# A change to a kernel

A Trainium2 kernel in Tile for eight cores. Each change is traced through the code before it is run; then its result is given, and at the end why.

## The inputs

From the reference program:

~~~python
D_MODEL = 1024
BATCH = 1
SEQ = 1024
DEPTH = 1
D_CONV = D_MODEL
CONV_K = 3
HEAD_DIM = 64
N_HEADS = 16
N_KV_HEADS = 4
GROUP = N_HEADS // N_KV_HEADS
D_ATTN = N_HEADS * HEAD_DIM
D_KV = N_KV_HEADS * HEAD_DIM
WINDOW = 128
BLOCK = 128
ROT_DIM = HEAD_DIM // 4
ROPE_THETA = 500000.0
ATTN_SCALE = 1.0 / math.sqrt(HEAD_DIM)
NEG_INF = -1e30
D_FF = ((8 * D_MODEL // 3 + 255) // 256) * 256
EPS = 1e-5
IN_WIDTHS = (D_CONV, D_CONV, D_CONV, D_ATTN, D_KV, D_KV, D_MODEL, D_MODEL)
N_IN = sum(IN_WIDTHS)
SPLIT_POINTS = tuple(int(v) for v in np.cumsum(IN_WIDTHS)[:-1])
kernel_name = "hybrid_gated_conv_swa_sink_block"
_drawn_inputs = setup_float32
def setup_float32(seed: int = 0) -> dict:
    key = jax.random.key(0)
    ks = jax.random.split(key, 13)
    f32 = jnp.float32
    def w(k, shape, fan_in):
        return jax.random.normal(k, shape, f32) * (fan_in ** -0.5)
    def gain(k, shape):
        return 1.0 + 0.05 * jax.random.normal(k, shape, f32)
    return {
        "x": jax.random.normal(ks[0], (BATCH, SEQ, D_MODEL), f32),
        "g_mix": gain(ks[1], (DEPTH, D_MODEL)),
        "w_in": w(ks[2], (DEPTH, D_MODEL, N_IN), D_MODEL),
        "conv_w": w(ks[3], (DEPTH, CONV_K, D_CONV), CONV_K),
        "attn_sinks": 0.5 * jax.random.normal(ks[4], (DEPTH, N_HEADS), f32),
        "w_conv_out": w(ks[5], (DEPTH, D_CONV, D_MODEL), D_CONV),
        "w_attn_out": w(ks[6], (DEPTH, D_ATTN, D_MODEL), D_ATTN),
        "w_o": w(ks[7], (DEPTH, D_MODEL, D_MODEL), D_MODEL),
        "g_ffn": gain(ks[8], (DEPTH, D_MODEL)),
        "w_gate_up": w(ks[9], (DEPTH, D_MODEL, 2 * D_FF), D_MODEL),
        "w_down": w(ks[10], (DEPTH, D_FF, D_MODEL), D_FF),
        "g_final": gain(ks[11], (D_MODEL,)),
    }
def setup_float32(seed=0):
    import zlib
    import numpy as np
    out = dict(_drawn_inputs(seed))
    spreads = {}
    factors = {'attn_sinks': 8.0}
    for name, (base, spread) in spreads.items():
        noise = np.random.default_rng([zlib.crc32(name.encode()), seed]).standard_normal(out[name].shape)
        drawn = base * np.exp(spread * noise) if base else spread * noise
        out[name] = __import__('jax').numpy.asarray(drawn.astype(out[name].dtype))
    for name, factor in factors.items():
        out[name] = (out[name] * factor).astype(out[name].dtype)
    return out
def setup_inputs():
    return {k: jnp.asarray(v).astype(jnp.bfloat16) for k, v in setup_float32(0).items()}
~~~

## The kernel

This version passes the check below.

~~~python
import math
import numpy as np
import ml_dtypes
from concourse import mybir, bass
from concourse.libnrt import (
    PhysicalAddress,
    get_dma_mask_from_physical,
    logical_to_physical_core_id,
)
AF = mybir.ActivationFunctionType
ALU = mybir.AluOpType
BF = mybir.dt.bfloat16
F32 = mybir.dt.float32
EPS = 1e-5
DFF = 2816
HF = DFF // 2
NT = HF // 128
def input_shard_spec():
    return {}
def _tables():
    cst0 = np.zeros((128, 384), np.float32)
    cst0[:, 256:384] = np.roll(np.eye(128), 64, axis=1)
    cst0[:, 0:128] = np.eye(128)
    for b in (0, 64):
        for i in range(8):
            cst0[b + 8 + i, 128 + b + i] = -1.0
            cst0[b + i, 128 + b + 8 + i] = 1.0
    cst1 = np.zeros((8, 128, 1288), np.float32)
    inv = 500000.0 ** (-np.arange(0, 16, 2, dtype=np.float32) / 16)
    q = np.arange(128)[:, None]
    j = np.arange(256)[None, :]
    rel = q + 128 - j
    ok = (rel >= 0) & (rel < 128)
    for c in range(8):
        g = c // 2
        pos = np.arange(384, dtype=np.float32) + (256 * g - 128)
        pos = np.maximum(pos, 0)
        ang = pos[None, :] * inv[:, None]
        cst1[c, :, 0:384] = 1.0
        for b in (0, 64):
            cst1[c, b : b + 8, 0:384] = np.cos(ang)
            cst1[c, b + 8 : b + 16, 0:384] = np.cos(ang)
            cst1[c, b : b + 8, 384:768] = np.sin(ang)
            cst1[c, b + 8 : b + 16, 384:768] = np.sin(ang)
        okA = ok & ((j >= 128) | (g > 0))
        cst1[c, :, 768:1024] = np.where(okA, 0.0, -1e30)
        cst1[c, :, 1024:1280] = np.where(ok, 0.0, -1e30)
        cst1[c, :, 1280:1288] = 1.0 if g > 0 else 0.0
    bf = ml_dtypes.bfloat16
    return cst0.astype(bf), cst1.reshape(8 * 128, 1288).astype(bf)
def kernel(tc, ins, outs):
    nc = tc.nc
    out = outs[0]
    cst0_np, cst1_np = _tables()
    cst0_d = nc.inline_tensor(cst0_np, name="cst0_tab")
    cst1_d = nc.inline_tensor(cst1_np, name="cst1_tab")
    pid = nc.sync.partition_id()
    h = pid % 2
    row0 = (pid // 2) * 256
    SYNC = mybir.DependencyInfo(mybir.DependencyClass.Sync, mybir.DependencyReason.DATA)
    loads = []
    DEPTH = 2
    def load(dst, src):
        d = nc.sync.dma_start(out=dst, in_=src)
        if len(loads) >= DEPTH:
            tc.add_manual_dep(d.ins, loads[-DEPTH].ins.name, SYNC, reason="queue depth")
        loads.append(d)
        return d
    import contextlib
    with contextlib.ExitStack() as st:
        pool = st.enter_context(tc.sbuf_pool(name="sb", bufs=1))
        rot = st.enter_context(tc.sbuf_pool(name="rot", bufs=2))
        w8p = st.enter_context(tc.sbuf_pool(name="w8p", bufs=11))
        psp = st.enter_context(tc.tile_pool(name="ps", bufs=8, space=bass.MemoryType.PSUM))
        def ps(dtype=F32):
            n = 512 if dtype == F32 else 1024
            return psp.tile([128, n], dtype, name="pst", tag="ps")
        def sb(shape, dtype=BF, name=None):
            return pool.tile(shape, dtype, name=name)
        def w8(shape):
            return w8p.tile(shape, BF, name="w8", tag="w8")
        attF = sb([128, 8, 128], name="attF")
        cyF = sb([128, 8, 128], name="cyF")
        gcF = sb([128, 8, 128], name="gcF")
        gaF = sb([128, 8, 128], name="gaF")
        xp = sb([128, 8, 128], name="xp")
        rsp = sb([128, 128], F32, name="rsp")
        rz = sb([128, 1024], name="rz")
        outF = sb([128, 8, 1024], name="outF")
        ones = sb([128, 8], name="ones")
        nc.gpsimd.memset(ones[:], 1.0)
        onesf = sb([128, 128], F32, name="onesf")
        nc.gpsimd.memset(onesf[:], 1.0)
        sq = sb([128, 8, 128], name="sq")
        zz = sq[:, 0:4, :].rearrange("p a b -> p (a b)")
        nc.vector.memset(zz, 0.0)
        za = sb([128, 1], F32, name="za")
        nc.scalar.activation(za[:], zz[:, 0:1], AF.Exp)
        pw = ps()
        for _ in range(8):
            nc.tensor.matmul(pw[:], lhsT=zz[:, 0:128], rhs=zz, start=True, stop=True)
        nhalf = sb([128, 128], F32, name="nhalf")
        nc.gpsimd.memset(nhalf[:], -0.5)
        cst0 = sb([128, 384], name="cst0")
        nc.scalar.dma_start(out=cst0[:], in_=cst0_d[:, :])
        ident = cst0[:, 0:128]
        perm = cst0[:, 128:256]
        swap = cst0[:, 256:384]
        gfin = sb([128, 1024], name="gfin")
        nc.scalar.dma_start(out=gfin[:], in_=ins["g_final"][:].partition_broadcast(128))
        vec = sb([16, 128], name="vec")
        vecc = sb([12, 128], name="vecc")
        nc.scalar.dma_start(out=vec[0:8, :], in_=ins["g_mix"][0].rearrange("(a b) -> a b", b=128))
        nc.scalar.dma_start(out=vec[8:16, :], in_=ins["g_ffn"][0].rearrange("(a b) -> a b", b=128))
        X = ins["x"][0]
        xA = sb([128, 1024], name="xA")
        xB = sb([128, 1024], name="xB")
        xH = sb([128, 1024], name="xH")
        load(xA[:], X[bass.ds(row0, 128), :])
        load(xB[:], X[bass.ds(row0 + 128, 128), :])
        for k in range(3):
            nc.sync.dma_start(
                out=vecc[4 * k : 4 + 4 * k, :],
                in_=ins["conv_w"][0][k, bass.ds(h * 512, 512)].rearrange("(a b) -> a b", b=128),
            )
        W = ins["w_in"][0].rearrange("(k p) n -> p k n", p=128)
        def seg(name, off, size, pieces):
            t = w8([128, 8, size]) if size == 512 else sb([128, 8, size], name=name)
            w = size // pieces
            def go(i):
                load(t[:, :, i * w : (i + 1) * w], W[:, :, bass.ds(h * size + (off + i * w), w)])
            return t, go
        wq, go_q = seg("wq", 3072, 512, 1)
        wk, go_k = seg("wk", 4096, 128, 1)
        wv, go_v = seg("wv", 4352, 128, 1)
        wcx, go_cx = seg("wcx", 2048, 512, 2)
        wcc, go_cc = seg("wcc", 1024, 512, 2)
        wcb, go_cb = seg("wcb", 0, 512, 2)
        wgc, go_gc = seg("wgc", 4608, 512, 2)
        wga, go_ga = seg("wga", 5632, 512, 2)
        for k0 in (0, 4):
            load(wq[:, k0 : k0 + 4, :], W[:, k0 : k0 + 4, bass.ds(h * 512 + 3072, 512)])
        load(xH[:], X[bass.ds((row0 + 896) % 1024, 128), :])
        go_k(0)
        go_v(0)
        cst1 = sb([128, 1288], name="cst1")
        load(cst1[:], cst1_d[bass.ds(pid * 128, 128), :])
        sinkb = sb([128, 8], name="sinkb")
        nc.sync.dma_start(
            out=sinkb[:], in_=ins["attn_sinks"][0, bass.ds(h * 8, 8)].partition_broadcast(128)
        )
        for i in range(2):
            go_cx(i)
            go_cc(i)
            go_cb(i)
        for i in range(2):
            go_gc(i)
        for i in range(2):
            go_ga(i)
        def mid_w(name):
            src = ins[name][0].rearrange("(k p) n -> p k n", p=128)
            res = []
            for half in range(2):
                t = w8([128, 4, 1024])
                for e in range(2):
                    k0 = half * 4 + e * 2
                    load(t[:, 2 * e : 2 * e + 2, :], src[:, k0 : k0 + 2, :])
                res.append(t)
            return lambda k, lo, n: res[k // 4][:, k % 4, lo : lo + n]
        Wc = mid_w("w_conv_out")
        Wa = mid_w("w_attn_out")
        xO = sb([128, 1024], name="xO")
        load(xO[:], X[bass.ds(pid * 128, 128), :])
        Wo = mid_w("w_o")
        GU = ins["w_gate_up"][0].rearrange("(k p) n -> p k n", p=128)
        gus = [[], []]
        for c0, w in ((0, 512), (512, 512), (1024, 384)):
            ts = [w8([128, 8, w]) for _ in range(2)]
            for lo in range(0, w, 256):
                n = min(256, w - lo)
                for e in range(2):
                    load(ts[e][:, :, lo : lo + n], GU[:, :, bass.ds(h * HF + (e * DFF + c0 + lo), n)])
            for e in range(2):
                gus[e].append(ts[e])
        Wg = lambda k, i: gus[0][i // 4][:, k, (i % 4) * 128 : (i % 4) * 128 + 128]
        Wu = lambda k, i: gus[1][i // 4][:, k, (i % 4) * 128 : (i % 4) * 128 + 128]
        wd_s = ins["w_down"][0]
        wds = []
        late = []
        for i0, n in ((0, 4), (4, 4), (8, 3)):
            t = w8([128, n, 1024])
            for e in range(0, n, 2):
                m = min(2, n - e)
                late.append(load(
                    t[:, e : e + m, :],
                    wd_s[bass.ds(h * HF + (i0 + e) * 128, m * 128), :].rearrange("(k p) n -> p k n", p=128),
                ))
            wds.append(t)
        Wd = lambda i, c: wds[i // 4][:, i % 4, c * 512 : (c + 1) * 512]
        pt = ps(BF)
        nc.tensor.transpose(pt[:, 0:16], vec[:, :], ident[0:16, 0:16])
        gv = sb([128, 16], F32, name="gv")
        nc.vector.tensor_copy(gv[:], pt[:, 0:16])
        hT = sb([128, 8, 384], name="hT")
        rstd = {}
        def rms(n, xt):
            ms = sb([128, 1], F32, name=f"ms{n}")
            junk = rot.tile([128, 1024], BF, name="junk", bufs=1)
            if n == 1:
                nc.vector.tensor_tensor_reduce(
                    out=junk[:], in0=xt[:], in1=xt[:], scale=1.0 / 1024, scalar=0.0,
                    op0=ALU.mult, op1=ALU.add, accum_out=ms[:],
                )
            else:
                nc.scalar.activation(junk[:], xt[:], AF.Square, scale=1.0 / 32, accum_out=ms[:])
            rs = sb([128, 1], F32, name=f"rs{n}")
            nc.gpsimd.tensor_scalar(ms[:], ms[:], EPS, None, op0=ALU.add)
            nc.gpsimd.tensor_tensor(rs[:], ms[:], nhalf[:, 0:1], op=ALU.pow)
            dg = sb([128, 128], name=f"dg{n}")
            nc.vector.tensor_scalar(dg[:], ident, rs[:], None, op0=ALU.mult)
            rstd[n] = dg
        def turn(n, xt, col):
            dg = rstd[n]
            for hf in range(2):
                p = ps()
                pv = p[:].rearrange("p (a b) -> p a b", b=128)
                for kk in range(4):
                    k = hf * 4 + kk
                    nc.tensor.matmul(
                        pv[:, kk, :], lhsT=xt[:, k * 128 : (k + 1) * 128], rhs=dg[:],
                        start=True, stop=True,
                    )
                if hf == 0:
                    nc.vector.tensor_tensor(
                        hT[:, 0:4, col : col + 128], pv,
                        gv[:, 0:4].unsqueeze(2).to_broadcast([128, 4, 128]), op=ALU.mult,
                    )
                else:
                    for kk in range(4):
                        nc.scalar.mul(hT[:, 4 + kk, col : col + 128], pv[:, kk, :], gv[:, 4 + kk : 5 + kk])
        rms(0, xA)
        rms(1, xB)
        turn(0, xA, 128)
        turn(1, xB, 256)
        qr = sb([128, 4, 256], name="qr")
        kr = sb([128, 384], name="kr")
        vb = sb([128, 3, 128], name="vb")
        C = cst1[:, 0:384]
        S = cst1[:, 384:768]
        def rope(dst, src, lo, n):
            p2 = ps()
            nc.tensor.matmul(p2[:, 0:n], lhsT=perm, rhs=src, start=True, stop=True)
            t2 = rot.tile([128, 384], BF, name="ropet")
            nc.vector.tensor_tensor(t2[:, 0:n], p2[:, 0:n], S[:, lo : lo + n], op=ALU.mult)
            nc.vector.tensor_tensor(dst, src, C[:, lo : lo + n], op=ALU.mult)
            nc.vector.tensor_tensor(dst, dst, t2[:, 0:n], op=ALU.add)
        qbs = []
        for j in range(4):
            p = ps()
            for k in range(8):
                nc.tensor.matmul(
                    p[:, 0:256],
                    lhsT=wq[:, k, j * 128 : (j + 1) * 128],
                    rhs=hT[:, k, 128:384], start=(k == 0), stop=(k == 7),
                )
            qb = sb([128, 256], name=f"qb{j}")
            nc.scalar.copy(qb[:], p[:, 0:256])
            qbs.append(qb)
            if j == 0:
                rms(2, xH)
            if j == 2:
                turn(2, xH, 0)
        p = ps()
        for k in range(8):
            nc.tensor.matmul(p[:, 0:384], lhsT=wk[:, k, :], rhs=hT[:, k, :], start=(k == 0), stop=(k == 7))
        kb = sb([128, 384], name="kb")
        nc.scalar.mul(kb[:], p[:, 0:384], 0.125)
        p = ps()
        for r in range(3):
            for k in range(8):
                nc.tensor.matmul(
                    p[:, r * 128 : (r + 1) * 128], lhsT=hT[:, k, r * 128 : (r + 1) * 128],
                    rhs=wv[:, k, :], start=(k == 0), stop=(k == 7),
                )
        nc.scalar.mul(vb[:].rearrange("p a b -> p (a b)"), p[:, 0:384], 0.5)
        rope(kr[:], kb[:], 0, 384)
        for j in range(4):
            rope(qr[:, j, :], qbs[j][:], 128, 256)
        pt = ps(BF)
        nc.tensor.transpose(pt[:, 0:12], vecc[:, :], ident[0:12, 0:12])
        cvw = sb([128, 12], F32, name="cvw")
        nc.vector.tensor_copy(cvw[:], pt[:, 0:12])
        ks = sb([128, 384], name="ks")
        p = ps()
        nc.tensor.matmul(p[:, 0:384], lhsT=swap, rhs=kr[:], start=True, stop=True)
        nc.scalar.copy(ks[:], p[:, 0:384])
        sinkf = sb([128, 8], F32, name="sinkf")
        nc.vector.tensor_copy(sinkf[:], sinkb[:])
        flag = sb([128, 1], F32, name="flag")
        nc.vector.tensor_copy(flag[:], cst1[:, 1280:1281])
        att = sb([128, 2, 4, 128], name="att")
        cy = sb([128, 2, 4, 128], name="cy")
        gcs = sb([128, 2, 4, 128], name="gcs")
        gas = sb([128, 2, 4, 128], name="gas")
        def attn_scores(j):
            mx = rot.tile([128, 4], F32, name="mx", bufs=4)
            res = []
            for e in range(2):
                p = ps()
                lo = 64 * e
                for b in range(2):
                    nc.tensor.matmul(
                        p[:, b * 256 : (b + 1) * 256],
                        lhsT=qr[lo : lo + 64, j, b * 128 : (b + 1) * 128],
                        rhs=(kr if e == j // 2 else ks)[lo : lo + 64, b * 128 : b * 128 + 256],
                        start=True, stop=True,
                    )
                tt = rot.tile([128, 2, 256], F32, name="tt", bufs=3)
                sk = sinkf[:, 2 * j + e : 2 * j + e + 1]
                for b in range(2):
                    nc.vector.tensor_tensor_reduce(
                        out=tt[:, b, :], in0=p[:, b * 256 : (b + 1) * 256],
                        in1=cst1[:, 768 + 256 * b : 1024 + 256 * b], scale=1.0, scalar=sk,
                        op0=ALU.add, op1=ALU.max, accum_out=mx[:, 2 * e + b : 2 * e + b + 1],
                    )
                res.append(tt)
            ngm = rot.tile([128, 4], F32, name="ngm", bufs=4)
            nc.vector.tensor_scalar(ngm[:], mx[:], -1.0, None, op0=ALU.mult)
            es = rot.tile([128, 4], F32, name="es", bufs=4)
            nc.vector.tensor_tensor(
                es[:].rearrange("p (e b) -> p e b", e=2),
                ngm[:].rearrange("p (e b) -> p e b", e=2),
                sinkf[:, 2 * j : 2 * j + 2].unsqueeze(2).to_broadcast([128, 2, 2]),
                op=ALU.add,
            )
            pr = rot.tile([128, 4, 256], BF, name="pr", bufs=4)
            sm = rot.tile([128, 4], F32, name="sm", bufs=4)
            for e in range(2):
                for b in range(2):
                    i = 2 * e + b
                    nc.scalar.activation(
                        pr[:, i, :], res[e][:, b, :], AF.Exp, bias=ngm[:, i : i + 1], scale=1.0,
                        accum_out=sm[:, i : i + 1],
                    )
            nc.scalar.activation(es[:], es[:], AF.Exp)
            nc.vector.tensor_tensor(sm[:], sm[:], es[:], op=ALU.add)
            nc.vector.reciprocal(sm[:], sm[:])
            for i in range(4):
                if i % 2:
                    nc.scalar.mul(pr[:, i, :], pr[:, i, :], sm[:, i : i + 1])
                else:
                    nc.vector.tensor_scalar(pr[:, i, :], pr[:, i, :], sm[:, i : i + 1], None, op0=ALU.mult)
            return pr
        def attn_turn(pr):
            p = ps(BF)
            for i in range(4):
                for kb_ in range(2):
                    n = 2 * i + kb_
                    nc.tensor.transpose(
                        p[:, n * 128 : (n + 1) * 128], pr[:, i, kb_ * 128 : (kb_ + 1) * 128], ident
                    )
            pT = rot.tile([128, 8, 128], BF, name="pT")
            nc.vector.tensor_copy(pT[:].rearrange("p a b -> p (a b)"), p[:])
            return pT
        def attn_out(j, pT):
            o = ps()
            for e in range(2):
                lo = 64 * e
                for b in range(2):
                    for kb_ in range(2):
                        nc.tensor.matmul(
                            o[lo : lo + 64, b * 128 : (b + 1) * 128],
                            lhsT=vb[:, b + kb_, 64 * (j // 2) : 64 * (j // 2) + 64],
                            rhs=pT[:, 4 * e + 2 * b + kb_, :],
                            start=(kb_ == 0), stop=(kb_ == 1),
                        )
            nc.scalar.copy(att[:, :, j, :], o[:, 0:256].rearrange("p (b r) -> p b r", b=2))
        def conv(t):
            cs = slice(t * 128, (t + 1) * 128)
            pcx, pcc, pcb = ps(), ps(), ps()
            for w, p, lo in ((wcx, pcx, 126), (wcc, pcc, 126), (wcb, pcb, 128)):
                for k in range(8):
                    nc.tensor.matmul(
                        p[:, 0 : 384 - lo], lhsT=w[:, k, cs], rhs=hT[:, k, lo:384],
                        start=(k == 0), stop=(k == 7),
                    )
            cxs = rot.tile([128, 258], BF, name="cxs")
            nc.scalar.copy(cxs[:], pcx[:, 0:258])
            u = rot.tile([128, 258], BF, name="u")
            nc.vector.tensor_tensor(u[:], pcc[:, 0:258], cxs[:], op=ALU.mult)
            nc.vector.tensor_scalar(u[:, 0:2], u[:, 0:2], flag[:], None, op0=ALU.mult)
            y = rot.tile([128, 256], BF, name="y")
            wc = lambda i: cvw[:, 4 * i + t : 1 + 4 * i + t]
            nc.vector.tensor_scalar(y[:], u[:, 0:256], wc(0), None, op0=ALU.mult)
            nc.vector.scalar_tensor_tensor(y[:], in0=u[:, 1:257], scalar=wc(1), in1=y[:], op0=ALU.mult, op1=ALU.add)
            nc.vector.scalar_tensor_tensor(y[:], in0=u[:, 2:258], scalar=wc(2), in1=y[:], op0=ALU.mult, op1=ALU.add)
            nc.vector.scalar_tensor_tensor(
                cy[:, :, t, :], in0=pcb[:, 0:256].rearrange("p (b r) -> p b r", b=2), scalar=0.5,
                in1=y[:].rearrange("p (b r) -> p b r", b=2), op0=ALU.mult, op1=ALU.mult,
            )
        def gates(w, dst, t):
            if True:
                p = ps()
                for e in range(2):
                    for k in range(8):
                        nc.tensor.matmul(
                            p[:, e * 256 : (e + 1) * 256], lhsT=w[:, k, (t + e) * 128 : (t + e + 1) * 128],
                            rhs=hT[:, k, 128:384], start=(k == 0), stop=(k == 7),
                        )
                nc.scalar.activation(
                    dst[:, :, t : t + 2, :], p[:].rearrange("p (t b r) -> p b t r", t=2, b=2), AF.Tanh, scale=0.5
                )
        G8 = [list(range(8))]
        shared = [attF[:], cyF[:], gcF[:], gaF[:], xp[:], rsp[:], rz[:], outF[:]]
        with tc.collective(replica_groups=G8, shared_outs=shared, sems=8) as cc:
            def arms():
                for arm in tc.SwitchCoreId([mybir.EngineType.Pool], n=128):
                    ph = int(arm) % 128
                    yield ph, ph % 2, PhysicalAddress.from_phys(ph), PhysicalAddress.from_phys(ph ^ 1)
            def spread(src, dst, sem):
                for ph, hh, me, peer in arms():
                    for b, to in ((1 - hh, peer), (hh, me)):
                        cc.remote_dma(
                            dst[:, 4 * hh : 4 * hh + 4, :].rearrange("p a b -> p (a b)"),
                            src[:, b].rearrange("p a b -> p (a b)"),
                            remote_sem=cc.sems[sem], pid=to.pnc, routing_id=to.rid, dma_engine_mask=0xFFFF,
                        )
                cc.wait_inc(cc.sems[sem], 32, acquire=[dst[:]])
            def to_peer(src, dst, sem):
                for ph, hh, me, peer in arms():
                    cc.remote_dma(
                        dst, src, remote_sem=cc.sems[sem], pid=peer.pnc, routing_id=peer.rid, dma_engine_mask=0xFFFF
                    )
                cc.wait_inc(cc.sems[sem], 16, acquire=[dst])
            S0 = attn_scores(0)
            conv(0)
            S1 = attn_scores(1)
            conv(1)
            S2 = attn_scores(2)
            conv(2)
            T0 = attn_turn(S0)
            S3 = attn_scores(3)
            conv(3)
            attn_out(0, T0)
            T1 = attn_turn(S1)
            spread(cy, cyF, 1)
            gates(wgc, gcs, 0)
            attn_out(1, T1)
            T2 = attn_turn(S2)
            gates(wgc, gcs, 2)
            spread(gcs, gcF, 2)
            attn_out(2, T2)
            T3 = attn_turn(S3)
            gates(wga, gas, 0)
            attn_out(3, T3)
            spread(att, attF, 0)
            gates(wga, gas, 2)
            spread(gas, gaF, 3)
            nc.scalar.activation(za[:], za[:], AF.Silu)
            mg = [sb([128, 4, 128], name=f"mg{b}") for b in range(2)]
            def proj(w, src):
                res = []
                for b in range(2):
                    p = ps()
                    for oo in range(4):
                        o = b * 4 + oo
                        for k in range(8):
                            nc.tensor.matmul(
                                p[:, oo * 128 : (oo + 1) * 128], lhsT=w(k, o * 128, 128),
                                rhs=src[:, k, :], start=(k == 0), stop=(k == 7),
                            )
                    res.append(p)
                return res
            pc = proj(Wc, cyF)
            m1 = []
            for b in range(2):
                m = sb([128, 512], name=f"m1{b}")
                nc.vector.scalar_tensor_tensor(
                    m[:], in0=gcF[:, 4 * b : 4 * b + 4, :].rearrange("p a b -> p (a b)"), scalar=1.0,
                    in1=pc[b][:], op0=ALU.add, op1=ALU.mult,
                )
                m1.append(m)
            pa = proj(Wa, attF)
            for b in range(2):
                m2 = rot.tile([128, 512], BF, name="m2")
                nc.vector.scalar_tensor_tensor(
                    m2[:], in0=gaF[:, 4 * b : 4 * b + 4, :].rearrange("p a b -> p (a b)"), scalar=1.0,
                    in1=pa[b][:], op0=ALU.add, op1=ALU.mult,
                )
                nc.vector.tensor_tensor(
                    mg[b][:].rearrange("p a b -> p (a b)"), m1[b][:], m2[:], op=ALU.add
                )
            px = [ps(), ps()]
            for half in range(2):
                for b in range(2):
                    for oo in range(4):
                        o = b * 4 + oo
                        reg = px[b][:, oo * 128 : (oo + 1) * 128]
                        if half == 0:
                            nc.tensor.matmul(
                                reg, lhsT=xO[:, o * 128 : (o + 1) * 128], rhs=ident, start=(oo == 0), stop=False,
                            )
                        for kk in range(4):
                            nc.tensor.matmul(
                                reg, lhsT=Wo(half * 4 + kk, o * 128, 128), rhs=mg[half][:, kk, :],
                                start=False, stop=(half == 1 and oo == 3 and kk == 3),
                            )
            xo = sb([128, 8, 128], name="xo")
            x2T = sb([128, 8, 128], name="x2T")
            for b in range(2):
                for e in range(2):
                    o = b * 4 + e * 2
                    src = px[b][:, e * 256 : (e + 1) * 256].rearrange("p (a b) -> p a b", a=2)
                    nc.vector.tensor_tensor(
                        xo[:, o : o + 2, :], src,
                        gv[:, 8 + o : 10 + o].unsqueeze(2).to_broadcast([128, 2, 128]), op=ALU.mult,
                    )
                nc.scalar.activation(
                    sq[:, b * 4 : b * 4 + 4, :].rearrange("p a b -> p (a b)"), px[b][:], AF.Square, scale=1.0 / 32
                )
            to_peer(xo[:].rearrange("p a b -> p (a b)"), xp[:].rearrange("p a b -> p (a b)"), 4)
            for b in range(2):
                nc.scalar.copy(x2T[:, b * 4 : b * 4 + 4, :].rearrange("p a b -> p (a b)"), px[b][:])
            rsB = sb([128, 256], F32, name="rsB")
            rc = sb([128, 1], F32, name="rc")
            dgo = sb([128, 128], F32, name="dgo")
            def stats():
                p = ps()
                for k in range(8):
                    nc.tensor.matmul(p[:, 0:1], lhsT=sq[:, k, :], rhs=ones[:, 0:1], start=(k == 0), stop=(k == 7))
                nc.vector.tensor_scalar(rc[:], p[:, 0:1], EPS, None, op0=ALU.add)
                nc.gpsimd.tensor_tensor(rc[:], rc[:], nhalf[:, 0:1], op=ALU.pow)
                nc.vector.tensor_scalar(dgo[:], ident, rc[:], None, op0=ALU.mult)
            def stats2():
                p = ps()
                nc.tensor.matmul(p[:, 0:128], lhsT=onesf[:], rhs=dgo[:], start=True, stop=True)
                nc.vector.tensor_copy(rsB[:, 0:128], p[:, 0:128])
                to_peer(rsB[:, 0:128], rsp[:], 5)
                nc.vector.tensor_copy(rsB[:, 128:256], rsp[:])
            aT = []
            def ffn_mm(i, p, rhs, col):
                for e, w in enumerate((Wg, Wu)):
                    for k in range(8):
                        nc.tensor.matmul(
                            p[:, e * 256 + col : e * 256 + col + 128], lhsT=w(k, i),
                            rhs=rhs[:, k, :], start=(k == 0), stop=(k == 7),
                        )
            def ffn_act(i, p):
                t = rot.tile([128, 2, 256], BF, name="fft", bufs=3)
                nc.vector.tensor_tensor(
                    t[:], p[:].rearrange("p (e r) -> p e r", e=2),
                    rsB[:].unsqueeze(1).to_broadcast([128, 2, 256]), op=ALU.mult,
                )
                s = rot.tile([128, 256], BF, name="ffs", bufs=3)
                nc.scalar.activation(s[:], t[:, 0, :], AF.Silu)
                a = sb([128, 256], name=f"aT{i}")
                nc.vector.tensor_tensor(a[:], s[:], t[:, 1, :], op=ALU.mult)
                aT.append(a)
            AHEAD = 3
            pf = []
            for i in range(AHEAD):
                p = ps()
                pf.append(p)
                ffn_mm(i, p, xo, 0)
                if i == 0:
                    stats()
                if i == 1:
                    stats2()
            for i in range(AHEAD):
                ffn_mm(i, pf[i], xp, 128)
                ffn_act(i, pf[i])
            for i in range(AHEAD, NT):
                p = ps()
                ffn_mm(i, p, xo, 0)
                ffn_mm(i, p, xp, 128)
                ffn_act(i, p)
            pz = xA
            pp = [ps(), ps()]
            for i in range(NT):
                for c in range(2):
                    nc.tensor.matmul(
                        pp[c][:], lhsT=aT[i][:, 128:256], rhs=Wd(i, c),
                        start=(i == 0), stop=(i == NT - 1),
                    )
            nc.vector.tensor_copy(pz[:, 0:512], pp[0][:])
            nc.scalar.copy(pz[:, 512:1024], pp[1][:])
            to_peer(pz[:], rz[:], 6)
            po = [ps(), ps()]
            yb = xB
            sst = sb([128, 2], F32, name="sst")
            for c in range(2):
                for i in range(NT):
                    nc.tensor.matmul(
                        po[c][:], lhsT=aT[i][:, 0:128], rhs=Wd(i, c),
                        start=(i == 0), stop=False,
                    )
                for oo in range(4):
                    nc.tensor.matmul(
                        po[c][:, oo * 128 : (oo + 1) * 128], lhsT=x2T[:, c * 4 + oo, :], rhs=ident,
                        start=False, stop=False,
                    )
                nc.tensor.matmul(po[c][:], lhsT=ident, rhs=rz[:, c * 512 : (c + 1) * 512], start=False, stop=True)
                junk = rot.tile([128, 512], BF, name="junk2", bufs=1)
                nc.scalar.activation(junk[:], po[c][:], AF.Square, scale=1.0 / 32, accum_out=sst[:, c : c + 1])
            rsf = sb([128, 1], F32, name="rsf")
            nc.vector.tensor_tensor(rsf[:], sst[:, 0:1], sst[:, 1:2], op=ALU.add)
            nc.gpsimd.tensor_scalar(rsf[:], rsf[:], EPS, None, op0=ALU.add)
            nc.gpsimd.tensor_tensor(rsf[:], rsf[:], nhalf[:, 0:1], op=ALU.pow)
            for c in range(2):
                cs = slice(c * 512, (c + 1) * 512)
                nc.vector.scalar_tensor_tensor(
                    yb[:, cs], in0=po[c][:], scalar=rsf[:], in1=gfin[:, cs], op0=ALU.mult, op1=ALU.mult
                )
            for arm in tc.SwitchCoreId([mybir.EngineType.Pool], n=256):
                lg = arm.logical
                r = lg % 8
                me = arm.pa.phys
                dst = logical_to_physical_core_id(lg - r, arm.node_id_4, trn_type="TRN2")
                mask = get_dma_mask_from_physical(me, dst)
                to = PhysicalAddress.from_phys(dst)
                cc.remote_dma(
                    outF[:, r, :], yb[:], remote_sem=cc.sems[7], pid=to.pnc, routing_id=to.rid, dma_engine_mask=mask
                )
                if r == 0:
                    tot = sum(
                        bin(get_dma_mask_from_physical(
                            logical_to_physical_core_id(lg + s, arm.node_id_4, trn_type="TRN2"), dst)).count("1")
                        for s in range(8)
                    )
                    cc.wait_inc(cc.sems[7], tot, acquire=[outF[:]])
            with tc.If(pid == 0):
                nc.sync.dma_start(out=out[0].rearrange("(r p) n -> p r n", p=128), in_=outF[:])
~~~

## The check

Each version is built for the chip and then run in the instruction-level simulator with its race detector on. The run must end, and the outputs must be finite and agree with the reference within bounds. A version can fail by a data race, a semaphore race, a deadlock, NaN or inf, wrong values, a read of memory that it has not written, or a refusal by the build. The simulator fills memory that was never written with NaN and refuses most reads of bytes that still belong to an earlier tile. Tile gives a tile its slot at its first write; tiles of one tag take their slots in the order in which the code first writes them, while other ready work may be reordered; a deadlock over slots is found when the kernel is built.

## Change 1, to the kernel above

~~~diff
--- before.py
+++ after.py
@@ -59,11 +59,12 @@
     row0 = (pid // 2) * 256
     SYNC = mybir.DependencyInfo(mybir.DependencyClass.Sync, mybir.DependencyReason.DATA)
     loads = []
-    DEPTH = 2
+    depth = [4]
     def load(dst, src):
         d = nc.sync.dma_start(out=dst, in_=src)
-        if len(loads) >= DEPTH:
-            tc.add_manual_dep(d.ins, loads[-DEPTH].ins.name, SYNC, reason="queue depth")
+        n = depth[0]
+        if len(loads) >= n:
+            tc.add_manual_dep(d.ins, loads[-n].ins.name, SYNC, reason="queue depth")
         loads.append(d)
         return d
     import contextlib
@@ -83,8 +84,8 @@
         cyF = sb([128, 8, 128], name="cyF")
         gcF = sb([128, 8, 128], name="gcF")
         gaF = sb([128, 8, 128], name="gaF")
-        xp = sb([128, 8, 128], name="xp")
-        rsp = sb([128, 128], F32, name="rsp")
+        xs = sb([128, 4, 8, 64], name="xs")
+        rsB = sb([128, 4, 64], F32, name="rsB")
         rz = sb([128, 1024], name="rz")
         outF = sb([128, 8, 1024], name="outF")
         ones = sb([128, 8], name="ones")
@@ -168,6 +169,7 @@
                 res.append(t)
             return lambda k, lo, n: res[k // 4][:, k % 4, lo : lo + n]
         Wc = mid_w("w_conv_out")
+        depth[0] = 2
         Wa = mid_w("w_attn_out")
         xO = sb([128, 1024], name="xO")
         load(xO[:], X[bass.ds(pid * 128, 128), :])
@@ -185,6 +187,7 @@
         Wg = lambda k, i: gus[0][i // 4][:, k, (i % 4) * 128 : (i % 4) * 128 + 128]
         Wu = lambda k, i: gus[1][i // 4][:, k, (i % 4) * 128 : (i % 4) * 128 + 128]
         wd_s = ins["w_down"][0]
+        depth[0] = 4
         wds = []
         late = []
         for i0, n in ((0, 4), (4, 4), (8, 3)):
@@ -411,8 +414,8 @@
                     dst[:, :, t : t + 2, :], p[:].rearrange("p (t b r) -> p b t r", t=2, b=2), AF.Tanh, scale=0.5
                 )
         G8 = [list(range(8))]
-        shared = [attF[:], cyF[:], gcF[:], gaF[:], xp[:], rsp[:], rz[:], outF[:]]
-        with tc.collective(replica_groups=G8, shared_outs=shared, sems=8) as cc:
+        shared = [attF[:], cyF[:], gcF[:], gaF[:], xs[:], rsB[:], rz[:], outF[:]]
+        with tc.collective(replica_groups=G8, shared_outs=shared, sems=12) as cc:
             def arms():
                 for arm in tc.SwitchCoreId([mybir.EngineType.Pool], n=128):
                     ph = int(arm) % 128
@@ -426,12 +429,14 @@
                             remote_sem=cc.sems[sem], pid=to.pnc, routing_id=to.rid, dma_engine_mask=0xFFFF,
                         )
                 cc.wait_inc(cc.sems[sem], 32, acquire=[dst[:]])
-            def to_peer(src, dst, sem):
+            def to_peer(pairs, sem):
                 for ph, hh, me, peer in arms():
-                    cc.remote_dma(
-                        dst, src, remote_sem=cc.sems[sem], pid=peer.pnc, routing_id=peer.rid, dma_engine_mask=0xFFFF
-                    )
-                cc.wait_inc(cc.sems[sem], 16, acquire=[dst])
+                    for src, dst in pairs:
+                        cc.remote_dma(
+                            dst, src, remote_sem=cc.sems[sem], pid=peer.pnc, routing_id=peer.rid,
+                            dma_engine_mask=0xFFFF,
+                        )
+                cc.wait_inc(cc.sems[sem], 16 * len(pairs), acquire=[dst for _, dst in pairs])
             S0 = attn_scores(0)
             conv(0)
             S1 = attn_scores(1)
@@ -505,23 +510,22 @@
                                 reg, lhsT=Wo(half * 4 + kk, o * 128, 128), rhs=mg[half][:, kk, :],
                                 start=False, stop=(half == 1 and oo == 3 and kk == 3),
                             )
-            xo = sb([128, 8, 128], name="xo")
             x2T = sb([128, 8, 128], name="x2T")
             for b in range(2):
                 for e in range(2):
                     o = b * 4 + e * 2
-                    src = px[b][:, e * 256 : (e + 1) * 256].rearrange("p (a b) -> p a b", a=2)
+                    src = px[b][:, e * 256 : (e + 1) * 256].rearrange("p (a s r) -> p s a r", a=2, s=2)
                     nc.vector.tensor_tensor(
-                        xo[:, o : o + 2, :], src,
-                        gv[:, 8 + o : 10 + o].unsqueeze(2).to_broadcast([128, 2, 128]), op=ALU.mult,
+                        xs[:, 0:4:3, o : o + 2, :], src,
+                        gv[:, 8 + o : 10 + o].unsqueeze(1).unsqueeze(3).to_broadcast([128, 2, 2, 64]), op=ALU.mult,
                     )
                 nc.scalar.activation(
                     sq[:, b * 4 : b * 4 + 4, :].rearrange("p a b -> p (a b)"), px[b][:], AF.Square, scale=1.0 / 32
                 )
-            to_peer(xo[:].rearrange("p a b -> p (a b)"), xp[:].rearrange("p a b -> p (a b)"), 4)
+            xv = xs[:].rearrange("p s a r -> p s (a r)")
+            to_peer([(xv[:, 0], xv[:, 1]), (xv[:, 3], xv[:, 2])], 4)
             for b in range(2):
                 nc.scalar.copy(x2T[:, b * 4 : b * 4 + 4, :].rearrange("p a b -> p (a b)"), px[b][:])
-            rsB = sb([128, 256], F32, name="rsB")
             rc = sb([128, 1], F32, name="rc")
             dgo = sb([128, 128], F32, name="dgo")
             def stats():
@@ -534,99 +538,149 @@
             def stats2():
                 p = ps()
                 nc.tensor.matmul(p[:, 0:128], lhsT=onesf[:], rhs=dgo[:], start=True, stop=True)
-                nc.vector.tensor_copy(rsB[:, 0:128], p[:, 0:128])
-                to_peer(rsB[:, 0:128], rsp[:], 5)
-                nc.vector.tensor_copy(rsB[:, 128:256], rsp[:])
-            aT = []
-            def ffn_mm(i, p, rhs, col):
+                nc.vector.tensor_copy(rsB[:, 0:4:3, :], p[:, 0:128].rearrange("p (s r) -> p s r", s=2))
+                to_peer([(rsB[:, 0], rsB[:, 1]), (rsB[:, 3], rsB[:, 2])], 5)
+            aT = [sb([128, NT, 128], name=f"aT{P}") for P in range(2)]
+            def gu(i, dst, rhs):
                 for e, w in enumerate((Wg, Wu)):
                     for k in range(8):
-                        nc.tensor.matmul(
-                            p[:, e * 256 + col : e * 256 + col + 128], lhsT=w(k, i),
-                            rhs=rhs[:, k, :], start=(k == 0), stop=(k == 7),
-                        )
-            def ffn_act(i, p):
-                t = rot.tile([128, 2, 256], BF, name="fft", bufs=3)
+                        nc.tensor.matmul(dst(e), lhsT=w(k, i), rhs=rhs(k), start=(k == 0), stop=(k == 7))
+            def ffn_act(t, s_in, dsts):
+                sl = rot.tile([128, 256], BF, name="ffs", bufs=3)
+                sv = sl[:].rearrange("p (a r) -> p a r", a=2)
+                nc.scalar.activation(sv, t(0), AF.Silu)
+                for n, d in enumerate(dsts):
+                    nc.vector.tensor_tensor(d, sv[:, n, :], t(1)[:, n, :], op=ALU.mult)
+            def wide(i):
+                p = ps()
+                v = p[:].rearrange("p (e s r) -> p e s r", e=2, s=4)
+                gu(i, lambda e: v[:, e, 0:4:3, :], lambda k: xs[:, 0:4:3, k, :])
+                return v
+            def wide2(i, v):
+                gu(i, lambda e: v[:, e, 1:3, :], lambda k: xs[:, 1:3, k, :])
+                t = rot.tile([128, 2, 2, 128], BF, name="fft", bufs=3)
                 nc.vector.tensor_tensor(
-                    t[:], p[:].rearrange("p (e r) -> p e r", e=2),
-                    rsB[:].unsqueeze(1).to_broadcast([128, 2, 256]), op=ALU.mult,
-                )
-                s = rot.tile([128, 256], BF, name="ffs", bufs=3)
-                nc.scalar.activation(s[:], t[:, 0, :], AF.Silu)
-                a = sb([128, 256], name=f"aT{i}")
-                nc.vector.tensor_tensor(a[:], s[:], t[:, 1, :], op=ALU.mult)
-                aT.append(a)
+                    t[:].rearrange("p e a r -> p e (a r)"), v.rearrange("p e s r -> p e (s r)"),
+                    rsB[:].rearrange("p s r -> p (s r)").unsqueeze(1).to_broadcast([128, 2, 256]), op=ALU.mult,
+                )
+                ffn_act(lambda e: t[:, e], 2, [aT[0][:, i, :], aT[1][:, i, :]])
+            def narrow(P, i):
+                p = ps()
+                v = p[:].rearrange("p (a e r) -> p a e r", a=2, e=2)
+                for n in range(2):
+                    gu(
+                        i + n, lambda e: v[:, n, e, :].rearrange("p (s r) -> p s r", s=2),
+                        lambda k: xs[:, 2 * P : 2 * P + 2, k, :],
+                    )
+                t = rot.tile([128, 2, 2, 128], BF, name="fft", bufs=3)
+                nc.vector.tensor_tensor(
+                    t[:].rearrange("p a e r -> p (a e) r"), p[:].rearrange("p (a r) -> p a r", a=4),
+                    rsB[:, 2 * P : 2 * P + 2, :].rearrange("p s r -> p (s r)").unsqueeze(1).to_broadcast([128, 4, 128]),
+                    op=ALU.mult,
+                )
+                sl = rot.tile([128, 2, 128], BF, name="ffs", bufs=3)
+                nc.scalar.activation(sl[:], t[:, :, 0, :], AF.Silu)
+                nc.vector.tensor_tensor(aT[P][:, i : i + 2, :], sl[:], t[:, :, 1, :], op=ALU.mult)
             AHEAD = 3
             pf = []
             for i in range(AHEAD):
-                p = ps()
-                pf.append(p)
-                ffn_mm(i, p, xo, 0)
+                pf.append(wide(i))
                 if i == 0:
                     stats()
                 if i == 1:
                     stats2()
             for i in range(AHEAD):
-                ffn_mm(i, pf[i], xp, 128)
-                ffn_act(i, pf[i])
-            for i in range(AHEAD, NT):
-                p = ps()
-                ffn_mm(i, p, xo, 0)
-                ffn_mm(i, p, xp, 128)
-                ffn_act(i, p)
+                wide2(i, pf[i])
             pz = xA
-            pp = [ps(), ps()]
-            for i in range(NT):
+            yb = xB
+            own = (slice(0, 64), slice(64, 128))
+            CS = (slice(0, 512), slice(512, 1024))
+            def residual(P, po, c):
+                for oo in range(4):
+                    nc.tensor.matmul(
+                        po[c][own[P], oo * 128 : (oo + 1) * 128],
+                        lhsT=x2T[:, c * 4 + oo, 64 * P : 64 * P + 64], rhs=ident,
+                        start=False, stop=False,
+                    )
+            def send_z(P, po, c):
+                src = po[c][own[1 - P], :]
+                dst = pz[own[1 - P], CS[c]]
+                if c == 0:
+                    nc.vector.tensor_copy(dst, src)
+                else:
+                    nc.scalar.copy(dst, src)
+                to_peer([(dst, rz[own[1 - P], CS[c]])], 6 + 2 * P + c)
+            def down(P, by_col):
+                po = [ps(), ps()]
+                def mm(i, c):
+                    if i < NT - 1:
+                        nc.tensor.matmul(po[c][:], lhsT=aT[P][:, i, :], rhs=Wd(i, c), start=(i == 0), stop=False)
+                        return
+                    for r in (own[1 - P], own[P]):
+                        nc.tensor.matmul(
+                            po[c][r, :], lhsT=aT[P][:, i, r], rhs=Wd(i, c), start=False, stop=(r == own[1 - P])
+                        )
+                    residual(P, po, c)
+                if by_col:
+                    for c in range(2):
+                        for i in range(NT):
+                            mm(i, c)
+                        send_z(P, po, c)
+                else:
+                    for i in range(NT):
+                        for c in range(2):
+                            mm(i, c)
+                    for c in range(2):
+                        send_z(P, po, c)
+                return po
+            def final(P, po):
+                r = own[P]
+                sst = sb([128, 2], F32, name=f"sst{P}")
+                rsf = sb([128, 1], F32, name=f"rsf{P}")
                 for c in range(2):
                     nc.tensor.matmul(
-                        pp[c][:], lhsT=aT[i][:, 128:256], rhs=Wd(i, c),
-                        start=(i == 0), stop=(i == NT - 1),
-                    )
-            nc.vector.tensor_copy(pz[:, 0:512], pp[0][:])
-            nc.scalar.copy(pz[:, 512:1024], pp[1][:])
-            to_peer(pz[:], rz[:], 6)
-            po = [ps(), ps()]
-            yb = xB
-            sst = sb([128, 2], F32, name="sst")
-            for c in range(2):
-                for i in range(NT):
-                    nc.tensor.matmul(
-                        po[c][:], lhsT=aT[i][:, 0:128], rhs=Wd(i, c),
-                        start=(i == 0), stop=False,
-                    )
-                for oo in range(4):
-                    nc.tensor.matmul(
-                        po[c][:, oo * 128 : (oo + 1) * 128], lhsT=x2T[:, c * 4 + oo, :], rhs=ident,
-                        start=False, stop=False,
-                    )
-                nc.tensor.matmul(po[c][:], lhsT=ident, rhs=rz[:, c * 512 : (c + 1) * 512], start=False, stop=True)
-                junk = rot.tile([128, 512], BF, name="junk2", bufs=1)
-                nc.scalar.activation(junk[:], po[c][:], AF.Square, scale=1.0 / 32, accum_out=sst[:, c : c + 1])
-            rsf = sb([128, 1], F32, name="rsf")
-            nc.vector.tensor_tensor(rsf[:], sst[:, 0:1], sst[:, 1:2], op=ALU.add)
-            nc.gpsimd.tensor_scalar(rsf[:], rsf[:], EPS, None, op0=ALU.add)
-            nc.gpsimd.tensor_tensor(rsf[:], rsf[:], nhalf[:, 0:1], op=ALU.pow)
-            for c in range(2):
-                cs = slice(c * 512, (c + 1) * 512)
-                nc.vector.scalar_tensor_tensor(
-                    yb[:, cs], in0=po[c][:], scalar=rsf[:], in1=gfin[:, cs], op0=ALU.mult, op1=ALU.mult
-                )
-            for arm in tc.SwitchCoreId([mybir.EngineType.Pool], n=256):
-                lg = arm.logical
-                r = lg % 8
-                me = arm.pa.phys
-                dst = logical_to_physical_core_id(lg - r, arm.node_id_4, trn_type="TRN2")
-                mask = get_dma_mask_from_physical(me, dst)
-                to = PhysicalAddress.from_phys(dst)
-                cc.remote_dma(
-                    outF[:, r, :], yb[:], remote_sem=cc.sems[7], pid=to.pnc, routing_id=to.rid, dma_engine_mask=mask
-                )
-                if r == 0:
-                    tot = sum(
-                        bin(get_dma_mask_from_physical(
-                            logical_to_physical_core_id(lg + s, arm.node_id_4, trn_type="TRN2"), dst)).count("1")
-                        for s in range(8)
-                    )
-                    cc.wait_inc(cc.sems[7], tot, acquire=[outF[:]])
-            with tc.If(pid == 0):
-                nc.sync.dma_start(out=out[0].rearrange("(r p) n -> p r n", p=128), in_=outF[:])
+                        po[c][r, :], lhsT=ident[own[1 - P], own[1 - P]], rhs=rz[own[1 - P], CS[c]],
+                        start=False, stop=True,
+                    )
+                    junk = rot.tile([128, 512], BF, name="junk2", bufs=1)
+                    nc.scalar.activation(junk[r, :], po[c][r, :], AF.Square, scale=1.0 / 32, accum_out=sst[r, c : c + 1])
+                nc.vector.tensor_tensor(rsf[r], sst[r, 0:1], sst[r, 1:2], op=ALU.add)
+                nc.gpsimd.tensor_scalar(rsf[r], rsf[r], EPS, None, op0=ALU.add)
+                nc.gpsimd.tensor_tensor(rsf[r], rsf[r], nhalf[r, 0:1], op=ALU.pow)
+                for c in range(2):
+                    nc.vector.scalar_tensor_tensor(
+                        yb[r, CS[c]], in0=po[c][r, :], scalar=rsf[r], in1=gfin[r, CS[c]],
+                        op0=ALU.mult, op1=ALU.mult,
+                    )
+                for arm in tc.SwitchCoreId([mybir.EngineType.Pool], n=256):
+                    lg = arm.logical
+                    k = lg % 8
+                    me = arm.pa.phys
+                    dst = logical_to_physical_core_id(lg - k, arm.node_id_4, trn_type="TRN2")
+                    mask = get_dma_mask_from_physical(me, dst)
+                    to = PhysicalAddress.from_phys(dst)
+                    cc.remote_dma(
+                        outF[r, k, :], yb[r, :], remote_sem=cc.sems[10 + P], pid=to.pnc, routing_id=to.rid,
+                        dma_engine_mask=mask,
+                    )
+                    if k == 0:
+                        tot = sum(
+                            bin(get_dma_mask_from_physical(
+                                logical_to_physical_core_id(lg + s, arm.node_id_4, trn_type="TRN2"), dst)).count("1")
+                            for s in range(8)
+                        )
+                        cc.wait_inc(cc.sems[10 + P], tot, acquire=[outF[r]])
+                with tc.If(pid == 0):
+                    nc.sync.dma_start(
+                        out=out[0].rearrange("(k s p) n -> s p k n", s=2, p=64)[P], in_=outF[r]
+                    )
+            for i in range(AHEAD, NT, 2):
+                narrow(0, i)
+            po0 = down(0, False)
+            narrow(1, AHEAD)
+            narrow(1, AHEAD + 2)
+            final(0, po0)
+            for i in range(AHEAD + 4, NT, 2):
+                narrow(1, i)
+            po1 = down(1, True)
+            final(1, po1)
~~~

### Trace

1. Inventory, in diff order.
- `depth = [4]`: load window, 4, then 2 from `Wa`, then 4 from `w_down`.
- `xs` [128,4,8,64] and `rsB` [128,4,64] F32 become shared; `xp`, `rsp`, `xo` and the old `rsB` go.
- `sems=12`; `to_peer` takes pairs and waits for 16 per pair.
- The x2 product goes to `xs[:, 0:4:3]`; semaphore 4 carries two transfers, and so does 5.
- `aT` becomes two tiles [128,11,128]. `wide`, `wide2` and `narrow` replace `ffn_mm`.
- `down` and `final` run once per half P, on semaphores 6 to 9 and 10 to 11. `out` is written in two DMAs.

2. Loads. Can the wider window close a cycle? `loads[-n].ins.name` always names an earlier load, so the added edges point backwards. In `w8p` the tiles are 6 (wq, three conv, two gates), 4 (Wc, Wa), 2 (Wo), 6 (gate/up) and 3 (down), 21 over 11 slots. The 12th, the first of Wo, takes wq's slot, which the q projections free. The last, the 21st, needs ten tiles released, through Wa; those readers need spreads and earlier weights only. No release depends on a later load.

3. Space. Removed per partition: xo 2048, xp 2048, rsp 512, rsB 1024, together 5632 bytes. Added: xs 4096 and rsB 1024, together 5120. `aT` is 11×512 = 5632 before and 2×2816 = 5632 after. The second `sst`/`rsf` pair is a few bytes before padding. There is no meaningful growth.

4. Slots of `xs`. `0:4:3` picks 0 and 3. The source view is `p s a r` of 2×2×64 out of 256 columns, so slot 0 gets the core's rows 0–63 and slot 3 its rows 64–127. Is the vector operand legal? Output, PSUM input and broadcast `gv` each have at most three free dimensions (2,2,64); the Trainium skill's vector-operand page names three 3-D patterns for this form. Only one input is in PSUM, which its PSUM page requires.

5. Exchange 4. The pairs are (0→1) and (3→2), each [128,512]. Local code writes only 0 and 3; the peer writes only 1 and 2, so bytes are disjoint whenever the peer arrives. Each transfer gives 16 with mask 0xFFFF, and the wait is 32, the full total, as in `spread`. `wide` reads 0 and 3 only; `wide2` reads `xs[:, 1:3]` after the wait that acquires both destinations.

6. `rsB`. `stats2` writes slots 0 and 3 from `p[:, 0:128]`, then exchange 5 fills 1 and 2. The first read of all four is in `wide2`, traced after `acquire` names slots 1 and 2. The peer's scale thus matches the peer's columns slot by slot.

7. PSUM groups in `wide`. For e=0 the eight matmuls into slots 0 and 3 finish; e=1 then starts and clears the bank's bits. Is data lost? The Trainium skill's PSUM page says bits are cleared, not data, and the e=0 group is already complete. `wide2` repeats this for columns of slots 1 and 2. `narrow` runs four complete groups in sequence, too.

8. FFN indices. `wide2` covers i = 0, 1, 2; t splits into a=0 (slots 0,1) for `aT[0]` and a=1 (slots 2,3) for `aT[1]`. `range(3, 11, 2)` gives 3, 5, 7, 9, each with i+1, so 3 to 10. For P=1: 3, 5, then 7, 9. All 11 blocks of both tiles exist before `down` reads them. The lambdas use n and e inside the same call, so late binding does no harm.

9. `down(0)`. Rows 0–63 of po are own, rows 64–127 the peer's first half. i=0 starts with all 128 rows and 512 columns, setting all bits. i=1..9 accumulate. i=10 splits into rows 64–127 with stop, then rows 0–63 without; `residual` adds x2T columns 0–63 to rows 0–63. For P=1, slot 2 (peer) gives rows 0–63 and slot 3 (own) rows 64–127; `own[1]` is 64–128, consistent.

10. Does reading the finished half while the other half stays open collide? `send_z` reads rows `own[1-P]`; open writes go to `own[P]`. These are different quadrants, which the PSUM page allows, and Tile orders same-bank pairs within a tile anyway.

11. Return path. `pz[own[1-P]]` lands in the peer's `rz[own[1-P]]`. `final` uses K=64 at `own[1-P]` for both ident and rz, with output at `own[P]`: for P=0, row tile 64 and column tile 0. Ident's diagonal block moves z row 64+i to output row i, which is that row. Could it overlap a TensorE write from another row tile? The previous writes there are K=128, not another row tile of one mode, and the rz matmul needs the peer's data, acquired on semaphores 6+2P+c. Each of 6, 7, 8, 9 receives one transfer of 16.

12. PSUM slots. Before the FFN: px 2, wide 3, stats and stats2 one each, 7 of 8. Later: po0 2 plus passing narrow tiles, then po1 2; po0's final readers do not need po1. No cycle.

13. Pool order. Every core sends z for P=0 before it waits. `final(0)` sends to core 0, where the wait on 10 needs only the eight P=0 sends; none needs core 0's P=1 work. Hence core 0's wait ends, and P=1 follows on 11 with the same total. That total counts mask engines; 64 partitions split evenly over up to 16. How remote transfers split is not printed.

14. Output. `outF[r, k]` rows 0–63 go out while rows 64–127 may be arriving: disjoint bytes. `(k s p)` is 8×2×64 = 1024, and `[P]` yields p,k,n matching `outF[r]`. `yb` and `pz` are also written by disjoint row halves. The statistics `rsf[r]`, `sst[r]` and `nhalf[r]` share start partitions 0 or 64.

15. Weighing. No fault was followed to failure. The riskiest new access is the peer's write into `xs` and `rsB` beside local writes to the same tiles; disjoint slots and `acquire=[dst for _, dst in pairs]` close it. Residual risk lies in the half-bank stop and in the mid-kernel `tc.If`. The forecast is a pass.

Verdict before the run: it passes the check (chance of passing: 82 in 100).

### Result

The version passed the check.

## Why change 1 passed

A near version failed with a semaphore race:

~~~text
concourse.bass_interp.WorkerRaceCondition: Worker process crashed during simulation: 7 (exit code 1), 8 (exit code 1)
Worker 7 raised bass_rust.SemaphoreRace: core 7 (I-3693) increments semaphore 107:collective_6_88 from 16 to 32 and is ordered neither after PE (I-5390)'s wait for it >= 16 nor after core 7 (I-2957) (incremented it to 16), which that wait counted: on hardware it may land first and be what that wait saw instead.
(The other workers' errors are in this exception's `raised`, and on stderr.)
~~~

From that version to this one:

~~~diff
--- before.py
+++ after.py
@@ -416,5 +416,5 @@
         G8 = [list(range(8))]
         shared = [attF[:], cyF[:], gcF[:], gaF[:], xs[:], rsB[:], rz[:], outF[:]]
-        with tc.collective(replica_groups=G8, shared_outs=shared, sems=10) as cc:
+        with tc.collective(replica_groups=G8, shared_outs=shared, sems=12) as cc:
             def arms():
                 for arm in tc.SwitchCoreId([mybir.EngineType.Pool], n=128):
@@ -610,5 +610,5 @@
                 else:
                     nc.scalar.copy(dst, src)
-                to_peer([(dst, rz[own[1 - P], CS[c]])], 6 + c)
+                to_peer([(dst, rz[own[1 - P], CS[c]])], 6 + 2 * P + c)
             def down(P, by_col):
                 po = [ps(), ps()]
@@ -661,5 +661,5 @@
                     to = PhysicalAddress.from_phys(dst)
                     cc.remote_dma(
-                        outF[r, k, :], yb[r, :], remote_sem=cc.sems[8 + P], pid=to.pnc, routing_id=to.rid,
+                        outF[r, k, :], yb[r, :], remote_sem=cc.sems[10 + P], pid=to.pnc, routing_id=to.rid,
                         dma_engine_mask=mask,
                     )
@@ -670,5 +670,5 @@
                             for s in range(8)
                         )
-                        cc.wait_inc(cc.sems[8 + P], tot, acquire=[outF[r]])
+                        cc.wait_inc(cc.sems[10 + P], tot, acquire=[outF[r]])
                 with tc.If(pid == 0):
                     nc.sync.dma_start(
~~~

The easiest place to break is the return of the down-projection partials, because `down` now runs for P=0 and P=1 and each run sends both column halves. The line that holds is `to_peer([(dst, rz[own[1 - P], CS[c]])], 6 + 2 * P + c)`: semaphores 6, 7, 8 and 9 each receive one transfer of 16, so a wait for 16 can be met by that transfer alone.

The near version wrote `6 + c`, so both P shared a slot. The message shows `collective_6_88` going from 16 to 32 by I-3693, with no order after PE (I-5390)'s wait for 16 or after I-2957. Likely I-2957 and I-3693 are the P=0 and P=1 sends with c=0, and I-5390 is the `rz` matmul of `final(0, po0)`.

The P=1 send writes the other partition half of `rz`; nothing shown orders it behind that matmul, and `wait_inc` itself holds no engine. The rule comes from the message: an increment that may land first must not be able to satisfy another transfer's wait. The Trainium skill's DMA page agrees: two DMAs in flight on one semaphore can fill a count early. The earlier kernel used slot 6 once.

On a chip. No chip run of this version is shown, and a pass in the simulator leaves that open.

The trace in hindsight. Step 11 decided it: "Each of 6, 7, 8, 9 receives one transfer of 16". It never says what reuse would cost, and step 15 names `xs` and `rsB` as the riskiest access instead.

Step 2 is false in "The 12th, the first of Wo": 6 + 4 tiles precede Wo, so its first tile is the 11th, in a fresh slot, and the 12th is its second. The ten releases for the 21st tile recount correctly.

Step 13 is false in "core 0's wait ends, and P=1 follows on 11": `wait_inc` executes nothing on Pool; later accesses to `outF[r]` wait. Its even split over engines is a guess about unprinted behaviour.

The pass settles, in the simulator, step 15's doubts on the half-bank stop and `tc.If`.

To carry over. When an exchange that ran once is split into several passes, check that each pass has its own semaphore, or that one wait takes the full total, or that something orders a later pass's increment after the earlier pass's wait or after the earlier pass's increment. Writing disjoint bytes does not supply that order.
